# A change to a kernel

A Trainium2 kernel in Tile for eight cores. Each change is traced through the code before it is run; then its result is given, and at the end why.

## The inputs

From the reference program:

~~~python
D_MODEL = 1024
BATCH = 1
SEQ = 256
DEPTH = 2
CONV_DIM = 512
CONV_WIDTH = 31
SB_HEADS = 8
SB_HEAD_DIM = 64
SB_DIM = SB_HEADS * SB_HEAD_DIM
SB_BLOCK = 128
GLA_HEADS = 4
GLA_DK = 128
GLA_DV = 128
GLA_KDIM = GLA_HEADS * GLA_DK
GLA_VDIM = GLA_HEADS * GLA_DV
GLA_GATE_RANK = 16
GLA_GATE_TAU = 16.0
GLA_CHUNK = 64
N_BRANCH = 3
IN_SIZES = (2 * CONV_DIM, 3 * SB_DIM, GLA_KDIM, GLA_KDIM, GLA_VDIM, GLA_VDIM, GLA_GATE_RANK, N_BRANCH * D_MODEL)
IN_COLS = 2 * CONV_DIM + 3 * SB_DIM + 2 * GLA_KDIM + 2 * GLA_VDIM + GLA_GATE_RANK + N_BRANCH * D_MODEL
D_FF = 2816
N_EXPERTS = 8
TOP_K = 2
D_FF_EXPERT = 3584
N_ADA = 6
EPS = 1e-6
kernel_name = 'hybrid_gated_conv_stickbreak_gla_moe'
_drawn_inputs = setup_float32
def setup_float32(seed: int = 0) -> dict:
    key = jax.random.key(0)
    ks = iter(jax.random.split(key, 40))
    def nrm(shape, scale):
        return jax.random.normal(next(ks), shape, jnp.float32) * scale
    def gain(shape):
        return 1.0 + nrm(shape, 0.02)
    L = DEPTH
    ND = (DEPTH + 1) // 2
    NM = DEPTH // 2
    return {
        'x': nrm((BATCH, SEQ, D_MODEL), 1.0),
        'c': nrm((BATCH, D_MODEL), 1.0),
        'ada_w': nrm((L, D_MODEL, N_ADA * D_MODEL), 0.5 * D_MODEL ** -0.5),
        'ada_b': nrm((L, N_ADA * D_MODEL), 0.02),
        'mix_pre_g': gain((L, D_MODEL)),
        'mix_post_g': gain((L, D_MODEL)),
        'ffn_pre_g': gain((L, D_MODEL)),
        'ffn_post_g': gain((L, D_MODEL)),
        'w_in': nrm((L, D_MODEL, IN_COLS), D_MODEL ** -0.5),
        'gla_a2': nrm((L, GLA_GATE_RANK, GLA_KDIM), GLA_GATE_RANK ** -0.5),
        'gla_a_b': nrm((L, GLA_KDIM), 0.02),
        'conv_dw': nrm((L, CONV_WIDTH, CONV_DIM), CONV_WIDTH ** -0.5),
        'conv_dw_b': nrm((L, CONV_DIM), 0.02),
        'conv_ln_g': gain((L, CONV_DIM)),
        'conv_ln_b': nrm((L, CONV_DIM), 0.02),
        'gla_norm_g': gain((L, GLA_VDIM)),
        'w_conv_out': nrm((L, CONV_DIM, D_MODEL), CONV_DIM ** -0.5),
        'w_sb_out': nrm((L, SB_DIM, D_MODEL), SB_DIM ** -0.5),
        'w_gla_out': nrm((L, GLA_VDIM, D_MODEL), GLA_VDIM ** -0.5),
        'w_o': nrm((L, D_MODEL, D_MODEL), D_MODEL ** -0.5),
        'ffn_w_gate': nrm((ND, D_MODEL, D_FF), D_MODEL ** -0.5),
        'ffn_w_up': nrm((ND, D_MODEL, D_FF), D_MODEL ** -0.5),
        'ffn_w_down': nrm((ND, D_FF, D_MODEL), D_FF ** -0.5),
        'router_w': nrm((NM, D_MODEL, N_EXPERTS), D_MODEL ** -0.5),
        'moe_w_gate': nrm((NM, N_EXPERTS, D_MODEL, D_FF_EXPERT), D_MODEL ** -0.5),
        'moe_w_up': nrm((NM, N_EXPERTS, D_MODEL, D_FF_EXPERT), D_MODEL ** -0.5),
        'moe_w_down': nrm((NM, N_EXPERTS, D_FF_EXPERT, D_MODEL), D_FF_EXPERT ** -0.5),
    }
def setup_float32(seed=0):
    import zlib
    import numpy as np
    out = dict(_drawn_inputs(seed))
    spreads = {}
    factors = {'mix_post_g': 2.83,
     'ffn_post_g': 4.062,
     'gla_a_b': 8.0,
     'conv_dw_b': 4.358,
     'conv_ln_g': 3.386,
     'gla_norm_g': 8.0}
    for name, (base, spread) in spreads.items():
        noise = np.random.default_rng([zlib.crc32(name.encode()), seed]).standard_normal(out[name].shape)
        drawn = base * np.exp(spread * noise) if base else spread * noise
        out[name] = __import__('jax').numpy.asarray(drawn.astype(out[name].dtype))
    for name, factor in factors.items():
        out[name] = (out[name] * factor).astype(out[name].dtype)
    return out
def setup_inputs():
    return {k: jnp.asarray(v).astype(jnp.bfloat16) for k, v in setup_float32(0).items()}
~~~

## The kernel

This version passes the check below. Parts that the changes do not touch are left out, as marked.

~~~python
from concourse import mybir
import concourse.bass as bass
F32 = mybir.dt.float32
BF = mybir.dt.bfloat16
H16 = mybir.dt.float16
AF = mybir.ActivationFunctionType
OP = mybir.AluOpType
AXL = mybir.AxisListType
AX = ("core_a", "core_b", "hbm")
HD = ("core_a", "core_b")
G8 = [list(range(8))]
EPS = 1e-6
# ... lines 13 to 40 left out
def kernel(tc, ins, outs):
    nc = tc.nc
    V, A, P, PE = nc.vector, nc.scalar, nc.gpsimd, nc.tensor
# ... lines 44 to 52 left out
    wk = wk_cm.__enter__()
    def ps(name, dt=F32, w=512):
        return psp.tile([128, w], dt, name=name, tag="bank")
# ... lines 56 to 59 left out
    def after(r, *qs):
        for q in qs:
            tc.add_manual_dep(r.ins, q.ins.name, dep, reason="order")
        return r
    def busy(n, r):
        pw = ps("warm")
        for _ in range(n):
            r = after(PE.matmul(pw[:, 0:256], lhsT=idh[:], rhs=iof[:].rearrange("p a s -> p (a s)"), start=True, stop=True), r)
        return r
    def ACT(o, i, f, **kw):
        r = A.activation(o, i, f, **kw)
        if f in (AF.Exp, AF.Ln, AF.Tanh) and phase[0] is not None:
            tc.add_manual_dep(r.ins, phase[0].ins.name, dep, reason="table phase")
            phase[1].append(r)
        return r
    def set_phase(nm):
        p = A.preload_act_table_set(nm)
# ... lines 77 to 79 left out
    def sigmoid(o, x):
        V.tensor_scalar_max(o, x, -80.0)
        ACT(o, o, AF.Exp, scale=-1.0)
        ACT(o, o, AF.Ln, bias=1.0)
        ACT(o, o, AF.Exp, scale=-1.0)
# ... lines 85 to 88 left out
    def rsqrt(o, i, eps, scale=1.0):
        ACT(o, i, AF.Ln, bias=eps, scale=scale)
        ACT(o, o, AF.Exp, scale=-0.5)
# ... lines 92 to 97 left out
    onesf = cst.tile([128, 128], F32, name="onesf")
    V.memset(onesf[:], 1.0)
# ... lines 100 to 102 left out
    P.affine_select(out=idf[:], in_=onesf[:], pattern=[[-1, 128]], compare_op=OP.is_equal, fill=0.0, base=0, channel_multiplier=1)
    idb = cst.tile([128, 128], BF, name="idb")
    V.tensor_copy(idb[:], idf[:])
    idh = cst.tile([128, 128], H16, name="idh")
    V.tensor_copy(idh[:], idf[:])
    msk = cst.tile([128, 128], F32, name="msk")
    P.affine_select(out=msk[:], in_=onesf[:], pattern=[[1, 128]], compare_op=OP.is_gt, fill=0.0, base=0, channel_multiplier=-1)
    mneg = cst.tile([128, 128], BF, name="mneg")
    V.tensor_scalar(mneg[:], msk[:], 30000.0, -30000.0, OP.mult, OP.add)
# ... lines 112 to 118 left out
    P.affine_select(out=mg[:], in_=onesf[:], pattern=[[1, 128]], compare_op=OP.is_ge, fill=0.0, base=0, channel_multiplier=-1)
# ... lines 120 to 133 left out
    selt = cst.tile([16, 128], F32, name="selt")
    V.tensor_copy(selt[:], pst[0:16, 0:128])
# ... lines 136 to 170 left out
    flight, budget, gate, lastmm = [], [6.0], [None], [None]
    sync_dep = mybir.DependencyInfo(mybir.DependencyClass.Sync, mybir.DependencyReason.DATA)
    def LD(out, in_):
        r = nc.sync.dma_start(out=out, in_=in_)
        if gate[0] is not None:
            tc.add_manual_dep(r.ins, gate[0].ins.name, sync_dep, reason="load window")
        if phase[0] is not None:
# ... lines 178 to 189 left out
    def block(kind):
        if kind == "a":
            return wp.tile([128, 7168], BF, name="blka", tag="blka", bufs=5)
        return wp.tile([128, 5120], BF, name="blkb", tag="blkb", bufs=4)
    def part(b, o, *dims):
        n = 1
        for q in dims:
            n *= q
        v = b[:, o:o + n]
        if len(dims) == 2:
            return v.rearrange("p (a f) -> p a f", a=dims[0])
        return v.rearrange("p (a c f) -> p a c f", a=dims[0], c=dims[1])
    def load_ada(l):
        adaw[l] = part(block("a"), 0, 8, 768)
# ... lines 204 to 207 left out
    def load_mixer(l):
# ... lines 209 to 211 left out
        d["a"], d["b"] = block("a"), block("b")
        d["na"] = d["nb"] = 0
        def mk(nm, shape):
# ... lines 215 to 221 left out
            return part(d[w], d["n" + w] - n, *shape[1:])
        d["mk"] = mk
        d["ag"] = mk("wag", [128, 8, 128])
        LD(d["ag"][:, :, 0:64], dyn(w, 0, 64, 64))
        LD(d["ag"][:, :, 64:128], dyn(w, 512, 64, 64))
    def load_mixer_lr(l):
        w, d, mk = ins["w_in"][l], W[l], W[l]["mk"]
        d["lr"] = mk("wlr", [128, 8, 80])
        LD(d["lr"][:, :, 0:64], dyn(w, 4096, 64, 64))
        LD(d["lr"][:, :, 64:80], w[:, 4608:4624].rearrange("(k p) f -> p k f", p=128))
    def load_mixer_k(l):
        w, d, hd, mk = ins["w_in"][l], W[l], pid // 2, W[l]["mk"]
        d["gk"] = mk("wgk", [128, 8, 128])
        LD(d["gk"][:], w[:, bass.ds(hd * 128 + 3072, 128)].rearrange("(k p) f -> p k f", p=128))
        d["gq"] = mk("wgq", [128, 8, 128])
        LD(d["gq"][:], w[:, bass.ds(hd * 128 + 2560, 128)].rearrange("(k p) f -> p k f", p=128))
        d["qk"] = mk("wqk", [128, 8, 128])
        LD(d["qk"][:, :, 0:64], dyn(w, 1024, 64, 64))
        LD(d["qk"][:, :, 64:128], dyn(w, 1536, 64, 64))
    def load_mixer_v(l):
        w, d, hd, mk = ins["w_in"][l], W[l], pid // 2, W[l]["mk"]
        d["v"] = mk("wv", [128, 8, 192])
        LD(d["v"][:, :, 0:64], dyn(w, 2048, 64, 64))
        LD(d["v"][:, :, 64:128], dyn(w, 3584, 64, 64))
        oth = hd * 256 + 64 - pid * 64
        LD(d["v"][:, :, 128:192], w[:, bass.ds(nc.snap(oth + 3584, min_val=3584, max_val=4032), 64)].rearrange("(k p) f -> p k f", p=128))
    def load_gates(l, cs=(0, 1, 2)):
        w, d = ins["w_in"][l], W[l]
        if 0 in cs:
            d["gt"] = d["mk"]("wgt", [128, 8, 3, 128])
        for c in cs:
            LD(d["gt"][:, :, c, :], dyn(w, 4624 + 1024 * c, 128, 128))
    def load_outs(l):
        d = W[l]
        d["co"] = d["mk"]("wco", [128, 8, 128])
        src = ins["w_conv_out"][l].rearrange("(r c) f -> c r f", c=64)
        LD(d["co"][0:64], src)
        LD(d["co"][64:128], src)
        d["sg"] = d["mk"]("wsg", [128, 8, 128])
        LD(d["sg"][0:64], ins["w_sb_out"][l].rearrange("(r c) f -> c r f", c=64))
        LD(d["sg"][64:128], ins["w_gla_out"][l].rearrange("(r c) f -> c r f", c=64))
        d["o"] = d["mk"]("wo", [128, 8, 128])
        LD(d["o"][:], ins["w_o"][l].rearrange("(k p) f -> p k f", p=128))
    def load_ffn(n):
        d = W[0]
        if n == "gate":
            d["fa"] = block("a")
        if n != "down":
            d[n] = part(d["fa"], 2816 * (n == "up"), 8, 352)
            LD(d[n][:], ins["ffn_w_" + n][0].rearrange("(k p) f -> p k f", p=128))
            return
        d["down"] = part(block("b"), 0, 3, 1024)
        wd = ins["ffn_w_down"][0]
        LD(d["down"][:, 0:2, :], wd[0:256].rearrange("(k p) f -> p k f", p=128))
        LD(d["down"][0:96, 2, :], wd[256:352])
    MOE = []
    def load_gu(e, b=None, halves=(0, 1)):
        if 0 in halves:
            gu = part(block("a") if b is None else b, 0, 8, 896)
        else:
            gu = GU[e]
        one = e if isinstance(e, int) else bass.ds(e, 1)
        flat = lambda w: w if isinstance(e, int) else w.rearrange("o k f -> (o k) f")
        sg = flat(ins["moe_w_gate"][0, one]).rearrange("(k p) f -> p k f", p=128)
        su = flat(ins["moe_w_up"][0, one]).rearrange("(k p) f -> p k f", p=128)
        for h in halves:
            ks = slice(4 * h, 4 * h + 4)
            LD(gu[:, ks, 0:448], sg[:, ks, :])
            LD(gu[:, ks, 448:512], su[:, ks, 384:448])
            LD(gu[:, ks, 512:896], su[:, ks, 0:384])
        if isinstance(e, int):
# ... lines 293 to 304 stand in the diff
            DN[e] = dn
        return dn
    GU, DN = [None] * 8, [None] * 8
    load_ada(0)
    small_loads()
    load_mixer(0)
    load_mixer_lr(0)
    load_mixer_k(0)
    load_mixer_v(0)
    load_gates(0)
    load_outs(0)
    vec = cst.tile([128, 84], F32, name="vec")
    prt = ps("rowsA_ps", BF, 128)
    PE.transpose(prt[:, 0:20], rowsA[:], idb[0:20, 0:20])
    V.tensor_copy(vec[:, 64:84], prt[:, 0:20])
    cT = vec[:, 64:72]
    ce = cst.tile([128, 8], F32, name="ce")
    ce_i = ACT(ce[:], cT, AF.Exp, scale=-1.0)
    cond = cst.tile([128, 8], F32, name="cond")
    sig_mul(cond[:], ce[:], cT)
    chl = cst.tile([128, 8, 2], H16, name="chl")
    V.tensor_copy(chl[:, :, 0], cond[:])
    chl_i = V.tensor_tensor(chl[:, :, 1], cond[:], chl[:, :, 0], OP.subtract)
    def gather(ev, mine, pattern, kind="repeat"):
        with tc.collective(replica_groups=G8, shared_outs=[ev], sems=1) as cc:
            (r,) = cc.sems
            inc = cc.remote_dma_broadcast_einops(ev, mine, remote_sem=r, **{kind: pattern})
            cc.wait_inc(r, inc, acquire=[ev])
    def gather2(ev, mine, pattern, kind="repeat"):
        with tc.collective(replica_groups=G8, shared_outs=list(ev), sems=len(ev)) as cc:
            inc = [cc.remote_dma_broadcast_einops(e, m, remote_sem=q, **{kind: pattern}) for e, m, q in zip(ev, mine, cc.sems)]
            for e, i, q in zip(ev, inc, cc.sems):
                cc.wait_inc(q, i, acquire=[e])
    a2f = cst.tile([16, 2, 128], F32, name="a2f")
    def late_vectors():
        V.tensor_copy(rows2[0:70, 64:128], rows2[0:70, 0:64])
        prt2 = ps("rows2_ps", BF, 128)
        PE.transpose(prt2[:, 0:70], rows2[0:70, :], idb[0:70, 0:70])
        PE.transpose(prt2[:, 70:72], rows3[:], idb[0:2, 0:2])
        vec2 = cst.tile([128, 72], F32, name="vec2")
        V.tensor_copy(vec2[:], prt2[:, 0:72])
        hvec2 = cst.tile([128, 72], F32, name="hvec2")
        hv_i.append(V.tensor_scalar_mul(hvec2[:], vec2[:], 0.5))
        gng = cst.tile([128, 2], F32, name="gng")
        V.tensor_scalar_mul(gng[:], vec2[:, 68:70], 0.5 * float(128 ** 0.5))
        after(V.tensor_copy(a2f[:], a2b[:]), hv_i[0])
        return vec2, hvec2, gng
    hv_i = []
    ADA0, late, hc_i = [], [None], [None]
    MOD = [None, None]
    def ada(l):
        pm = ps(f"ada_ps{l}")
        for j in range(6):
            for k in range(8):
                PE.matmul(pm[:, 2 * j:2 * j + 2], lhsT=adaw[l][:, k, 128 * j:128 * j + 128], rhs=chl[:, k, :], start=(k == 0), stop=(k == 7))
        m0 = wk.tile([128, 6], F32, name=f"m0_{l}")
        V.reduce_sum(m0[:], pm[:, 0:12].rearrange("p (j t) -> p j t", t=2), axis=AXL.X)
        V.tensor_add(m0[:], m0[:], vec[:, 72 + 6 * l:78 + 6 * l])
        mod = cst.tile([128, 8, 6], F32, name=f"mod{l}")
        gather(mod[:], m0[:], "R p f -> S p R f")
        MOD[l] = mod
    def modulations(l):
        later = []
        m = MOD[l][:].rearrange("p r f -> p (r f)")
        d = {}
        d["shm"] = m[:, 0:8]
        d["shf"] = m[:, 24:32]
        g = lambda i: vec[:, 16 * i + 8 * l:16 * i + 8 * l + 8]
        for nm, sc, gi in (("am", 8, 0), ("af", 32, 2)):
            t = cst.tile([128, 8], F32, name=f"{nm}{l}")
            ADA0.append(V.scalar_tensor_tensor(t[:], m[:, sc:sc + 8], 1.0, g(gi), OP.add, OP.mult))
# ... lines 376 to 389 left out
    vec2, hvec2, gng = late_vectors()
# ... lines 391 to 401 left out
    after(ACT(xq[:, 0, :], xt[:, 0, :], AF.Square, accum_out=ss[:, 0:1]), ce_i)
    r = V.scalar_tensor_tensor(xq[:, 1, :], xt[:, 1, :], 1.0, xt[:, 1, :], OP.mult, OP.mult, accum_out=ss[:, 1:2])
    after(r, chl_i, hv_i[0])
# ... lines 405 to 410 left out
    hT = wk.tile([128, 2, 8, 4, 32], H16, name="hT", tag="hT", bufs=2)
# ... lines 412 to 417 left out
    PE.matmul(prs[:, 0:256], lhsT=onesf[:], rhs=rsd[:].rearrange("p j t -> p (j t)"), start=True, stop=True)
    rsb = wk.tile([128, 256], F32, name="rsb", tag="t1k", bufs=14)
    A.copy(rsb[:], prs[:, 0:256])
# ... lines 421 to 424 left out
    A.copy(X[:], pxo[:, 0:256].rearrange("p (k t) -> p k t", k=8))
    mod_i = modulations(0)
    for k in range(8):
        o, i = hT[:, k // 4, :, k % 4, :], xT[:, k, :].rearrange("p (r t) -> p r t", r=8)
        if k % 3 == 1:
            ACT(o, i, AF.Identity, scale=MOD[0]["am"][:, k:k + 1], bias=MOD[0]["shm"][:, k:k + 1])
        else:
            r = V.tensor_scalar(o, i, MOD[0]["am"][:, k:k + 1], MOD[0]["shm"][:, k:k + 1], OP.mult, OP.add)
            if k == 6:
                for q in mod_i:
                    after(q, r)
    def sub_norm(y, gp, a32, sh, l, nm):
# ... lines 437 to 440 left out
        def total(dst, a, b):
            return PE.matmul(dst[:, 0:32 * (b - a)], lhsT=onesf[:], rhs=sr[:, a:b].rearrange("p i t -> p (i t)"), start=True, stop=True)
        r = P.tensor_tensor(v[:, 3], X[:], X[:], OP.mult)
        if nm != "f0":
            tc.add_manual_dep(r.ins, hc_i[0].ins.name, dep, reason="behind the rows")
# ... lines 446 to 450 left out
        after(fold(4, 3, slice(0, 8)), late[0])
        total(pX, 4, 5)
        sX = wk.tile([128, 32], F32, name="sX", tag="sX")
        A.copy(sX[:], pX[:, 0:32])
# ... lines 455 to 458 left out
        for i, yp in enumerate(y):
# ... lines 460 to 465 left out
            if len(y) == 1:
                after(f, r)
            else:
                after(r, f)
            PE.matmul(pn[:, 0:32], lhsT=onesf[:], rhs=sr[:, i], start=(i == 0), stop=(i == len(y) - 1))
# ... lines 471 to 478 left out
        ACT(lg[:], pn[:, 0:32], AF.Ln, bias=epst[:, 1:2])
        ACT(rs[:], lg[:], AF.Exp, scale=-0.5)
        ACT(rq[:], lg[:], AF.Exp, scale=-1.0)
# ... lines 482 to 484 left out
        V.tensor_tensor(s2[:], pA[:, 32:64], rs[:], OP.mult)
        V.tensor_tensor(s3[:], s3[:], sX[:], OP.add)
        V.tensor_tensor(s2[:], s2[:], s3[:], OP.add)
        s3_i = V.tensor_scalar_max(s2[:], s2[:], 0.0)
        rs2 = wk.tile([128, 32], F32, name="rs2", tag="rs", bufs=2)
        rsqrt(rs2[:], s2[:], epst[:, 1:2])
        P.tensor_tensor(xa[:], xa[:], bc_mid(rs[:], 8), OP.mult)
        P.tensor_tensor(yg[:], yg[:], bc_mid(rs[:], 8), OP.mult)
        P.tensor_tensor(X[:], X[:], yg[:], OP.add)
        after(V.tensor_tensor(xa[:], xa[:], Xa[:], OP.add), s3_i)
        ho = cst.tile([128, 256], H16, name="ho", tag="ho", bufs=2)
        hv = ho[:].rearrange("p (k t) -> p k t", k=8)
        for q in (slice(0, 4), slice(4, 8)):
            V.tensor_tensor(xa[:, q], xa[:, q], bc_mid(rs2[:], 4), OP.mult)
            gate[0] = V.tensor_tensor(hv[:, q], xa[:, q], bc_last(sh[:, q], 32), OP.add)
        if nm != "m1":
            return None, ho
        h32 = cst.tile([128, 8, 32], F32, name="h32", tag="h32")
        V.tensor_tensor(h32[:], xa[:], bc_last(sh, 32), OP.add)
        return h32, ho
    def gather_h(hp):
        ho = hp[1]
        hh = wk.tile([128, 2, 8, 4, 32], H16, name="hT", tag="hT", bufs=2)
        gather2([hh[:, i].rearrange("p r k t -> p r (k t)") for i in range(2)], [ho[:, 128 * i:128 * i + 128] for i in range(2)], "R p f -> S p R f")
        return hh
    def mixer(l, hT):
        d = W[l]
        def proj(name, wt, M):
            pt = ps(name)
            pv = pt[0:M, 0:256].rearrange("p (r t) -> p r t", r=8)
            for k in range(8):
                lastmm[0] = PE.matmul(pv, lhsT=wt[:, k, :], rhs=hT[:, k // 4, :, k % 4, :], start=(k == 0), stop=(k == 7))
            return pt
        def wt(nm, shape, dt=F32, bufs=1):
            n = 1
            for q in shape[1:]:
                n *= q
            sh = {"hc": "pt", "me": "pr2"}.get(nm)
            if sh:
                return wk.tile(shape, dt, name=nm, tag=sh)
            if dt == F32 and n <= 256:
                return wk.tile(shape, dt, name=nm, tag="t1k", bufs=14)
            return wk.tile(shape, dt, name=nm, tag=nm, bufs=bufs)
        set_phase("exp_and_others")
        plr = proj(f"plr{l}", d["lr"], 80)
        if l:
            load_gu(1)
            load_dn(0, (0,))
        glr = wt("glr", [16, 256])
        A.copy(glr[:], plr[64:80, 0:256])
        tl = wt("tl", [64, 256])
        ACT(tl[:], plr[0:64, 0:256], AF.Tanh, scale=0.5)
        pag = proj(f"pag{l}", d["ag"], 128)
        tg = wt("tg", [64, 256])
        ACT(tg[:], pag[64:128, 0:256], AF.Tanh, scale=0.5)
        set_phase("natural_log_exp_and_others")
        Y = wt("Y", [128, 158], H16)
        V.memset(Y[0:64, 0:30], 0.0)
        V.scalar_tensor_tensor(Y[0:64, 30:158], tg[:, 0:128], 1.0, pag[0:64, 0:128], OP.add, OP.mult)
        V.scalar_tensor_tensor(Y[64:128, 0:158], tg[:, 98:256], 1.0, pag[0:64, 98:256], OP.add, OP.mult)
        pa = ps(f"pa{l}")
        PE.matmul(pa[:, 0:256], lhsT=a2f[:, l, :], rhs=glr[:], start=True, stop=True)
        gb = vec2[:, 70 + l:71 + l]
        gs = wt("gs", [128, 256])
        V.tensor_scalar(gs[:], pa[:, 0:256], gb, 0.0, OP.add, OP.min)
        gab = wt("gab", [128, 256])
        ACT(gab[:], pa[:, 0:256], AF.Abs, bias=gb)
        ACT(gab[:], gab[:], AF.Exp, scale=-1.0)
        ACT(gab[:], gab[:], AF.Ln, bias=1.0)
        V.tensor_tensor(gs[:], gs[:], gab[:], OP.subtract)
# ... lines 555 to 561 stand in the diff
        qT = wt("qT", [64, 256], H16)
        A.mul(qT[:], pqk[0:64, 0:256], 0.125)
        kT = wt("kT", [64, 256], H16)
        V.tensor_copy(kT[:], pqk[64:128, 0:256])
        sgg = wt("sgg", [64, 256])
        V.scalar_tensor_tensor(sgg[:], tl[:], 1.0, plr[0:64, 0:256], OP.add, OP.mult)
# ... lines 568 to 577 stand in the diff
        zz(pz, True)
        PE.matmul(pz[:, 256:384], lhsT=kT[:, 128:256], rhs=qT[:, 128:256], start=True, stop=True)
        pgk = proj(f"pgk{l}", d["gk"], 128)
        ki = wt("ki", [128, 256])
        V.tensor_tensor(ki[:], pgk[:, 0:256], ebn[:], OP.mult)
        ke = wt("ke", [128, 4, 64])
        dec = ebp[:].rearrange("p (n c) -> p n c", n=4)[:, :, 63]
        V.tensor_tensor(ke[:], ki[:].rearrange("p (n c) -> p n c", n=4), bc_last(dec, 64), OP.mult)
        pst = ps(f"pst{l}")
        PE.matmul(pst[0:2, 0:256], lhsT=sel[:], rhs=c1[:].rearrange("p a t -> p (a t)"), start=True, stop=True)
        st = wt("st", [2, 256])
        r = V.tensor_copy(st[:], pst[0:2, 0:256])
        gate[0] = r
        if l == 0:
            load_ada(1)
            load_ffn("down")
            load_ffn("gate")
        else:
            load_dn(0, (1,))
            load_gu(2)
            load_gu(3, halves=(0,))
        ste = wt("ste", [16, 256])
        gather(ste[:], st[:], "R p f -> S (R p) f")
        za = wt("za", [128, 384])
        after(ACT(za[:], pz[:, 0:384], AF.Abs), c1_i)
        ACT(za[:], za[:], AF.Exp, scale=-1.0)
        ACT(za[:], za[:], AF.Ln, bias=1.0)
        pgq = proj(f"pgq{l}", d["gq"], 128)
        pkt = ps(f"pkt{l}")
        kef = ke[:].rearrange("p n c -> p (n c)")
        PE.transpose(pkt[:, 0:128], kef[:, 0:128], idf[:])
        PE.transpose(pkt[0:64, 128:256], kef[:, 128:192], idf[:])
        qd = wt("qd", [128, 256])
        V.scalar_tensor_tensor(qd[:], pgq[:, 0:256], float(128 ** -0.5), ebp[:], OP.mult, OP.mult)
        ket = wt("ket", [128, 2, 128])
        A.copy(ket[:, 0, :], pkt[:, 0:128])
        A.copy(ket[0:64, 1, :], pkt[0:64, 128:256])
        nl = wt("nl", [128, 3, 128], H16)
        nlf = nl[:].rearrange("p a t -> p (a t)")
        V.scalar_tensor_tensor(nlf, pz[:, 0:384], 0.0, za[:], OP.max, OP.add)
        for a in (0, 2):
            V.tensor_tensor(nl[:, a, :], nl[:, a, :], msk[:], OP.mult)
        pay = wt("pay", [128, 384], H16)
        hc = wt("hc", [128, 8, 256], H16)
        for j in range(2):
            for i in range(2):
                hc_i[0] = P.tensor_copy(hc[:, 4 * i:4 * i + 4, 128 * j:128 * j + 128].rearrange("p k (r t) -> p k r t", r=4), hT[:, i, 4 * j:4 * j + 4].rearrange("p r k t -> p k r t"))
        psc = ps(f"psc{l}")
        for j in range(2):
# ... lines 627 to 640 stand in the diff
        ACT(msq[:], pb[:, 0:128], AF.Square, scale=1.0 / 512)
# ... lines 642 to 655 stand in the diff
        pds = [pda[:, 0:128], pdb[:, 0:128], pda[:, 128:256]]
        for n in range(3):
            p0 = 64 * (n % 2)
            PE.matmul(pds[n], lhsT=ket[p0:p0 + 64, n // 2, :], rhs=vs[p0:p0 + 64, n // 2, 64:192], start=True, stop=True)
        for n in range(3):
            s = wt(f"S{n}", [128, 128])
            if n == 0:
                V.tensor_copy(s[:], pds[0])
            else:
                S_i = V.scalar_tensor_tensor(s[:], S[-1][:], ebp[:, 64 * n + 63:64 * n + 64], pds[n], OP.mult, OP.add)
            S.append(s)
        pp = ps(f"pp{l}")
        zz(pp, False)
        PE.matmul(pp[:, 0:128], lhsT=idb[:], rhs=mneg[:], start=False, stop=False)
        PE.matmul(pp[:, 0:256], lhsT=nuh[:], rhs=nlf[:, 0:256], start=False, stop=False)
        PE.matmul(pp[:, 128:256], lhsT=noh[:], rhs=nlf[:, 256:384], start=False, stop=True)
        pp2 = ps(f"pp2{l}")
# ... lines 673 to 684 stand in the diff
        osq = wt("osq", [128, 256])
        ors = wt("ors", [64, 256])
        ot = wt("ot", [64, 256])
        po = [ps(f"po{l}{j}") for j in range(2)]
        for j in range(2):
# ... lines 690 to 722 stand in the diff
        pyb, pyg = [[ps(f"{n}{l}{h}") for h in range(2)] for n in ("pyb", "pyg")]
        for r in range(8):
            fl = dict(start=(r == 0), stop=(r == 7))
            PE.matmul(pc0[:, 0:128], lhsT=d["co"][0:64, r, :], rhs=evc[0:64, r, :], **fl)
            PE.matmul(pc1[:, 0:128], lhsT=d["co"][64:128, r, :], rhs=evc[64:128, r, :], **fl)
        ma = wt("ma", [128, 256])
        V.scalar_tensor_tensor(ma[:, 0:128], eg3[0][:, 0:128], 1.0, pc0[:, 0:128], OP.add, OP.mult)
        V.scalar_tensor_tensor(ma[:, 128:256], eg3[0][:, 128:256], 1.0, pc1[:, 0:128], OP.add, OP.mult)
        mb = wt("mb", [128, 256])
        mc = wt("mc", [128, 256])
        m16 = wt("m16", [128, 256], H16)
        for h in range(2):
            cs = slice(128 * h, 128 * h + 128)
            for r in range(8):
                fl = dict(start=(r == 0), stop=(r == 7))
                PE.matmul(pyb[h][:, 0:128], lhsT=d["sg"][0:64, r, :], rhs=ev[0:64, h, r, :], **fl)
                r_ = PE.matmul(pyg[h][:, 0:128], lhsT=d["sg"][64:128, r, :], rhs=ev[64:128, h, r, :], **fl)
            V.scalar_tensor_tensor(mb[:, cs], eg3[1][:, cs], 1.0, pyb[h][:, 0:128], OP.add, OP.mult)
            V.scalar_tensor_tensor(mc[:, cs], eg3[2][:, cs], 1.0, pyg[h][:, 0:128], OP.add, OP.mult)
            V.tensor_add(mb[:, cs], mb[:, cs], ma[:, cs])
            late[0] = V.tensor_add(m16[:, cs], mb[:, cs], mc[:, cs])
# ... lines 744 to 755 stand in the diff
            for r in range(8):
                lastmm[0] = PE.matmul(py[i][:, 0:128], lhsT=d["o"][:, r, :], rhs=me[:, i, r, :], start=(r == 0), stop=(r == 7))
            gate[0] = A.mul(yo[:, 4 * i:4 * i + 4, :], py[i][:, 0:128].rearrange("p (s t) -> p s t", s=4), 0.5)
        ye = wt("ye", [128, 8, 32])
        gather(ye[:], yo[:], "R p S f -> S p R f", kind="rearrange")
        if l == 0:
            load_mixer_lr(1)
            load_mixer_k(1)
        else:
            load_gu(3, halves=(1,))
            load_gu(4, halves=(0,))
            load_dn(2, (0,))
        return ye
    def evac(pt, banks):
        for k in range(8):
            src = banks[k // 2][:, 256 * (k % 2):256 * (k % 2) + 256].rearrange("p (s t) -> p s t", s=8)
            if k % 2:
                gate[0] = V.tensor_scalar_mul(pt[:, :, k, :], src, 0.5)
            else:
                A.mul(pt[:, :, k, :], src, 0.5)
    def exchange(pt, nm):
        pr = wk.tile([128, 2, 8, 128], H16, name="pr", tag="pr2")
        last = lastmm[0]
        gather2([pr[:, i] for i in range(2)], [pt[:, :, 4 * i:4 * i + 4, :].rearrange("p s k t -> p s (k t)") for i in range(2)], "R p S f -> S p R f", kind="rearrange")
        acc = [ps(f"acc_{nm}{i}") for i in range(2)]
        for _ in range(10):
            PE.matmul(acc[0][:, 0:256], lhsT=idh[:], rhs=pt[:, 7], start=True, stop=True)
        for i in range(2):
            for r in range(8):
                lastmm[0] = PE.matmul(acc[i][:, 0:128], lhsT=idh[:], rhs=pr[:, i, r, :], start=(r == 0), stop=(r == 7))
        lastmm[0] = last
        return [a[:, 0:128].rearrange("p (k t) -> p k t", k=4) for a in acc]
    def ffn(hT):
        d = W[0]
        set_phase("exp_and_others")
        act = wk.tile([128, 3, 256], H16, name="act", tag="hs", bufs=2)
        for i, M in enumerate((128, 128, 96)):
            pg, pu = ps(f"fg{i}"), ps(f"fu{i}")
            for pt, wn in ((pg, "gate"), (pu, "up")):
                pv = pt[0:M, 0:256].rearrange("p (r t) -> p r t", r=8)
                for k in range(8):
                    lastmm[0] = PE.matmul(pv, lhsT=d[wn][:, k, 128 * i:128 * i + M], rhs=hT[:, k // 4, :, k % 4, :], start=(k == 0), stop=(k == 7))
            if i == 0:
                load_mixer_v(1)
                load_gates(1)
                load_outs(1)
            e = wk.tile([128, 256], F32, name="fe", tag="th", bufs=2)
            ACT(e[0:M], pg[0:M, 0:256], AF.Tanh, scale=0.5)
            V.scalar_tensor_tensor(e[0:M], e[0:M], 1.0, pg[0:M, 0:256], OP.add, OP.mult)
            late[0] = V.tensor_tensor(act[0:M, i, :], e[0:M], pu[0:M, 0:256], OP.mult)
        banks = [ps(f"fd{b}") for b in range(4)]
        for m in range(8):
            dst = banks[m // 2][:, 256 * (m % 2):256 * (m % 2) + 256]
            for i, M in enumerate((128, 128, 96)):
                lastmm[0] = PE.matmul(dst, lhsT=d["down"][0:M, i, 128 * m:128 * m + 128], rhs=act[0:M, i, :], start=(i == 0), stop=(i == 2))
        pt = wk.tile([128, 8, 8, 32], H16, name="pt", tag="pt", bufs=1)
        evac(pt, banks)
        modulations(1)
        set_phase("natural_log_exp_and_others")
        load_gu(0)
        return exchange(pt, "ffn")
    def route(hl, ho, idle):
        hv = ho[:].rearrange("p (k t) -> p k t", k=8)
        pl = ps("pl")
        for k in range(8):
            PE.matmul(pl[0:32, 0:8], lhsT=hv[:, k, :], rhs=rwb[:, k, :], start=(k == 0), stop=False)
        for k in range(8):
            r = PE.matmul(pl[0:32, 0:8], lhsT=hl[:, k, :], rhs=rwb[:, k, :], start=False, stop=(k == 7))
        idle(r)
# ... lines 825 to 829 left out
        ACT(ex[:], pl[0:32, 0:8], AF.Exp, bias=nm1[:])
        cmb = wk.tile([32, 8], F32, name="cmb")
        den = wk.tile([32, 1], F32, name="den")
        gate[0] = V.scalar_tensor_tensor(cmb[:], pl[0:32, 0:8], mx[:, 1:2], ex[:], OP.is_ge, OP.mult, accum_out=den[:])
# ... lines 834 to 840 left out
        gather(call[:], ct[:], "R p f -> S p R f")
        return call, ct_i
    def token_rows(ho, nm, tag):
        hr = wk.tile([32, 1024], H16, name=nm, tag=tag, bufs=1 + (tag == "th"))
        pr_ = [ps(f"{nm}_ps{i}", H16, 1024) for i in range(2)]
        for k in range(8):
            PE.transpose(pr_[k // 4][0:32, 128 * (k % 4):128 * (k % 4) + 128], ho[:, 32 * k:32 * k + 32], idh[:])
        A.copy(hr[:, 0:512], pr_[0][0:32, 0:512])
        lastmm[0] = V.tensor_copy(hr[:, 512:1024], pr_[1][0:32, 0:512])
        return hr
    def share_rows(hr, nm):
        htok = wk.tile([128, 2, 1024], H16, name=nm, tag="hT", bufs=2)
        with tc.collective(replica_groups=G8, shared_outs=[htok[:]], sems=1) as cc:
            (r,) = cc.sems
            inc = 0
            for j in range(2):
                inc += cc.remote_dma_broadcast_einops(htok[:, j, :], hr[16 * j:16 * j + 16, :], remote_sem=r, repeat="R p f -> S (R p) f")
            cc.wait_inc(r, inc, acquire=[htok[:]])
        return htok
    def moe(h32, ho):
        ET = mybir.EngineType
        INR = "counts are clamped to 1..128, and the offsets are sums of counts of 512 places"
# ... lines 863 to 873 left out
        def zero(r, *ts):
            for t in ts:
                after(PE.matmul(t[:], lhsT=zer[:, 0:128], rhs=zer[:], start=True, stop=True), r)
        call, ct_i = route(hl, ho, lambda r: zero(r, *pgs, *pus))
        def behind(r):
            tc.add_manual_dep(r.ins, ct_i.ins.name, dep, reason="behind the routing")
        xh = wk.tile([128, 256], H16, name="xh")
        behind(V.tensor_copy(xh[:], X[:].rearrange("p k t -> p (k t)")))
# ... lines 882 to 884 left out
        behind(V.tensor_scalar_mul(gow[:], MOD[1]["gf"][:, bass.ds(pid, 1)], 1.0 / 32))
# ... lines 886 to 890 left out
        PE.matmul(pgp[:, 0:128], lhsT=onesf[:], rhs=gdi[:], start=True, stop=True)
        gpr = wk.tile([128, 128], F32, name="gpr")
        A.copy(gpr[:], pgp[:, 0:128])
# ... lines 894 to 898 left out
        gate[0] = xr_i
        load_gu(4, halves=(1,))
        load_dn(2, (1,))
        load_dn(3)
        load_gu(5, wk.tile([128, 7168], BF, name="gu5", tag="gu5"))
# ... lines 904 to 906 left out
        A.copy(rk[:], prk[0:8, 0:256])
        cum = wk.tile([8, 256], F32, name="cum")
        V.tensor_tensor_scan(cum[:], onesf[0:8, 0:1].broadcast_to([8, 256]), mk_[:], 0.0, OP.mult, OP.add)
# ... lines 910 to 920 left out
        V.tensor_scalar(nn[:, 1:2], cum[:, 255:256], -128.0, 0.0, OP.add, OP.max)
        pof = ps("pof")
        PE.matmul(pof[0:8, 0:2], lhsT=msk[0:8, 0:8], rhs=nn[:], start=True, stop=True)
        PE.matmul(pof[0:8, 2:3], lhsT=onesf[0:8, 0:8], rhs=nn[:, 0:1], start=True, stop=True)
        ofs = wk.tile([8, 4], F32, name="ofs")
        V.tensor_copy(ofs[:, 0:3], pof[0:8, 0:3])
        V.tensor_tensor(ofs[:, 1:2], ofs[:, 1:2], ofs[:, 2:3], OP.add)
# ... lines 928 to 930 left out
        PE.matmul(pin[0:1, 24:25], lhsT=nn[:, 1:2], rhs=onesf[0:8, 0:1], start=True, stop=True)
# ... lines 932 to 939 left out
        P.tensor_tensor(gs_[:], gs_[:], cum[:], OP.add)
# ... lines 941 to 952 left out
        def make_G(e, b):
            for j in range(2):
                r = V.tensor_scalar(G[:, j, e, :], iof[:, b, :], posT[:, 8 * j + e:8 * j + e + 1], None, OP.is_equal)
                if e:
                    tc.add_manual_dep(r.ins, ints_i.ins.name, dep, reason="behind the counts")
        def pick(e, phs, dyn_):
            hs = wk.tile([128, 8, 128], BF, name="hs", tag="hs", bufs=2)
            for h in range(2):
                ph = phs[h]
                for k in range(4):
                    for j in range(2):
                        c0 = 512 * h + 128 * k
                        lastmm[0] = mm(ph[:, 128 * k:128 * k + 128], htok[:, j, c0:c0 + 128], G[:, j, e, :], e, dyn_, start=(j == 0), stop=(j == 1))
                dst = hs[:, 4 * h:4 * h + 4, :].rearrange("p k s -> p (k s)")
                A.copy(dst, ph[:])
            return hs
        def gate_up(e, gu, hs, pg, pu, dyn_):
# ... lines 970 to 974 left out
            ACT(th[:], pg[:], AF.Tanh, scale=0.5)
            V.scalar_tensor_tensor(th[:], th[:], 1.0, pg[:], OP.add, OP.mult)
# ... lines 977 to 980 left out
        def down(e, dn, act, pds, off, dyn_):
            for h in range(2):
                pd = pds[h]
                for m in range(4):
                    c0 = 512 * h + 128 * m
                    for i in range(4):
                        mm(pd[:, 128 * m:128 * m + 128], dn[:, i, c0:c0 + 128], act[:, i, :], e, dyn_, start=(i == 0), stop=(i == 3))
# ... lines 988 to 991 left out
                else:
                    A.copy(dst, src)
# ... lines 994 to 1005 left out
        _, cnt = nc.values_load_multi_w_load_instructions(ints[:, 16:24], engines=[ET.PE], min_val=1, max_val=128, skip_runtime_bounds_check_because=INR)
# ... lines 1007 to 1013 left out
        for e in range(8):
            act = gate_up(e, GU[e], hs, pgs[e % 2], pus[e % 2], True)
            if e < 2:
                budget[0] = 30.0
                load_dn(e + 4)
# ... lines 1019 to 1022 left out
            if e == 1:
                _, off = nc.values_load_multi_w_load_instructions(ints[:, 0:8], engines=[ET.Activation, ET.DVE], min_val=0, max_val=512, skip_runtime_bounds_check_because=INR)
            if prev is not None:
                down(e - 1, DN[e - 1], prev, pds, off[e - 1], True)
                if e in (3, 4):
                    load_dn(e + 3)
            if e == 6:
                for c in range(4):
                    dst = (pgs if c < 2 else pus)[0]
                    after(PE.matmul(dst[:, 256 * (c % 2):256 * (c % 2) + 256], lhsT=onesh[:], rhs=r4[:, c, :], start=True, stop=True), lastmm[0])
                for c in range(2):
                    A.copy(bc[:, c, :], (pgs, pus)[c][0][:])
            if e == 7:
                for b in range(4):
# ... lines 1037 to 1039 left out
                    P.tensor_tensor(Sc[:, b, :], Sc[:, b, :], s2_[:], OP.add)
# ... lines 1041 to 1043 left out
        down(7, DN[7], prev, pds, off[7], True)
        over = nc.values_load(ints[:, 24:25], min_val=0, max_val=256)
        ph = phase[0]
        phase[0] = gate[0] = None
        with tc.If(over > 0):
            with tc.For_i(0, 8) as ei:
                _, off1 = nc.values_load_multi_w_load_instructions(ints[:, bass.ds(ei + 8, 1)], engines=[ET.Activation, ET.DVE], min_val=0, max_val=512, skip_runtime_bounds_check_because=INR)
                gu, dn = load_gu(ei), load_dn(ei)
# ... lines 1052 to 1055 left out
                down(0, dn, act, [ps("od0"), ps("od1")], off1[0], False)
# ... lines 1057 to 1061 left out
        for _ in range(6):
            PE.matmul(pyo[0][:], lhsT=zer[:, 0:128], rhs=zer[:], start=True, stop=True)
        with tc.collective(replica_groups=G8, shared_outs=[recv[:]], sems=2) as cc:
            inc = [cc.remote_dma_broadcast_einops(recv[:, i], ys[:, :, 256 * i:256 * i + 256], remote_sem=cc.sems[i], rearrange="R p S f -> S p R f") for i in range(2)]
            for i in range(2):
                cc.wait_inc(cc.sems[i], inc[i], acquire=[recv[:, i]])
        for i in range(2):
            for b in range(2 * i, 2 * i + 2):
                for r in range(8):
                    PE.matmul(pyt[i][:, 128 * (b % 2):128 * (b % 2) + 128], lhsT=recv[:, i, r, 128 * (b % 2):128 * (b % 2) + 128], rhs=idh[:], start=(r == 0), stop=(r == 7))
            A.mul(yt[:, 2 * i:2 * i + 2, :].rearrange("p b f -> p (b f)"), pyt[i][:, 0:256], 0.5)
# ... lines 1073 to 1078 left out
        for j in range(2):
            A.activation(junk[:, j], pyo[j][:, 0:128], AF.Square, scale=1.0 / 32, accum_out=mine[:, 128 + j:129 + j])
# ... lines 1081 to 1083 left out
        gather(fe[:, 0:8, :], mine[:], "R p f -> S p R f")
# ... lines 1085 to 1091 left out
        for j in range(2):
            fv = fe[:, 0:8, 64 * j:64 * j + 64].bitcast(H16)
            if j:
                A.mul(fo1[:], fv, s2[:, j:j + 1])
                V.tensor_tensor(fo[:, j], fo1[:], xv[:, j], OP.add)
            else:
                V.scalar_tensor_tensor(fo[:, j], fv, s2[:, j:j + 1], xv[:, j], OP.mult, OP.add)
            (nc.scalar if j else nc.sync).dma_start(out=ov_[j], in_=fo[:, j].rearrange("p r f -> p (r f)"))
    y = mixer(0, hT)
# ... lines 1101 to 1111 left out
    wk = mo_cm.__enter__()
# ... lines 1113 to 1115 left out
~~~

## The check

Each version is built for the chip and then run in the instruction-level simulator with its race detector on. The run must end, and the outputs must be finite and agree with the reference within bounds. A version can fail by a data race, a semaphore race, a deadlock, NaN or inf, wrong values, a read of memory that it has not written, or a refusal by the build. The simulator fills memory that was never written with NaN and refuses most reads of bytes that still belong to an earlier tile. Tile gives a tile its slot at its first write; tiles of one tag take their slots in the order in which the code first writes them, while other ready work may be reordered; a deadlock over slots is found when the kernel is built.

## Change 1, to the kernel above

~~~diff
--- before.py
+++ after.py
@@ -293,12 +293,12 @@
             GU[e] = gu
         return gu
     def load_dn(e, ps_=(0, 1)):
-        dn = part(block("b"), 0, 4, 1024) if 0 in ps_ else DN[e]
+        dn = part(block("b"), 0, 4, 1024) if not isinstance(e, int) or DN[e] is None else DN[e]
         wd = ins["moe_w_down"][0, e] if isinstance(e, int) else ins["moe_w_down"][0, bass.ds(e, 1)].rearrange("o k f -> (o k) f")
         if 0 in ps_:
             LD(dn[:, 0:2, :], wd[0:256].rearrange("(k p) f -> p k f", p=128))
+        if 1 in ps_:
             (V if isinstance(e, int) and e in (1, 2) else P).memset(dn[0:64, 3, :], 0.0)
-        if 1 in ps_:
             LD(dn[:, 2, :], wd[256:384])
             LD(dn[64:128, 3, :], wd[384:448])
         if isinstance(e, int):
@@ -555,7 +555,7 @@
         b16 = wt("b16", [128, 256])
         V.tensor_tensor_scan(b16[:], smk[:], gs[:], 0.0, OP.mult, OP.add)
         ebp = wt("ebp", [128, 256])
-        ACT(ebp[:], b16[:], AF.Exp, scale=1.0 / 16)
+        ebp_i = ACT(ebp[:], b16[:], AF.Exp, scale=1.0 / 16)
         ebn = wt("ebn", [128, 256])
         ACT(ebn[:], b16[:], AF.Exp, scale=-1.0 / 16)
         pqk = proj(f"pqk{l}", d["qk"], 128)
@@ -568,10 +568,11 @@
         pc = ps(f"pc{l}")
         for j in range(31):
             PE.matmul(pc[:, 0:128], lhsT=DG[l][:, j, :], rhs=Y[:, j:j + 128], start=(j == 0), stop=(j == 30))
-        c1 = wt("c1", [128, 2, 128])
+        c1 = wk.tile([128, 2, 128], F32, name="c1", tag="c1")
         cb = vec2[:, 62 + l:63 + l]
         ACT(c1[:, 0, :], pc[:, 0:128], AF.Identity, bias=cb)
         c1_i = ACT(c1[:, 1, :], pc[:, 0:128], AF.Square, bias=cb)
+        after(ebp_i, c1_i)
         pz = ps(f"pz{l}")
         def zz(dst, stop):
             PE.matmul(dst[:, 0:256], lhsT=kT[:, 0:128], rhs=qT[:], start=True, stop=stop)
@@ -627,14 +628,17 @@
             PE.matmul(psc[:, 128 * j:128 * j + 128], lhsT=ki[:, 128 * j:128 * j + 128], rhs=qd[:, 128 * j:128 * j + 128], start=True, stop=True)
         sc = wt("sc", [128, 2, 128])
         V.tensor_tensor(sc[:], psc[:, 0:256].rearrange("p (j c) -> p j c", j=2), bc_mid(mg[:], 2), OP.mult)
-        pvv = ps(f"pvv{l}")
+        pvv = [ps(f"pvv{l}{j}") for j in range(2)]
+        vs = wt("vs", [128, 2, 192])
+        pb = ps(f"pb{l}")
         for j in range(2):
             for k in range(8):
-                PE.matmul(pvv[:, 192 * j:192 * j + 192], lhsT=hc[:, k, 128 * j:128 * j + 128], rhs=d["v"][:, k, :], start=(k == 0), stop=(k == 7))
-        vs = wt("vs", [128, 2, 192])
-        A.copy(vs[:], pvv[:, 0:384].rearrange("p (j f) -> p j f", j=2))
-        pb = ps(f"pb{l}")
-        PE.matmul(pb[:, 0:256], lhsT=selt[:], rhs=ste[:], start=True, stop=True)
+                r = PE.matmul(pvv[j][:, 0:192], lhsT=hc[:, k, 128 * j:128 * j + 128], rhs=d["v"][:, k, :], start=(k == 0), stop=(k == 7))
+                if j and not k:
+                    after(r, pb_i)
+            A.copy(vs[:, j, :], pvv[j][:, 0:192])
+            if not j:
+                pb_i = after(PE.matmul(pb[:, 0:256], lhsT=selt[:], rhs=ste[:], start=True, stop=True), r)
         dd = wt("dd", [128, 128])
         V.scalar_tensor_tensor(dd[:], pb[:, 0:128], -1.0 / 512, c1[:, 0, :], OP.mult, OP.add)
         msq = wt("msq", [128, 128])
@@ -642,14 +646,21 @@
         V.scalar_tensor_tensor(msq[:], pb[:, 128:256], 1.0 / 512, msq[:], OP.mult, OP.subtract)
         V.tensor_scalar_max(msq[:], msq[:], 0.0)
         rsqrt(msq[:], msq[:], epst[:, 0:1])
-        V.tensor_tensor(dd[:], dd[:], msq[:], OP.mult)
+        V.scalar_tensor_tensor(dd[:], dd[:], vec2[:, 64 + l:65 + l], msq[:], OP.mult, OP.mult)
+        le = wt("le", [128, 128])
+        le_i = V.tensor_scalar(le[:], dd[:], vec2[:, 66 + l:67 + l], -80.0, OP.add, OP.max)
+        ACT(le[:], le[:], AF.Exp, scale=-1.0)
+        ACT(le[:], le[:], AF.Ln, bias=1.0)
+        ACT(le[:], le[:], AF.Exp, scale=-1.0)
         pgs_ = [None] * 3
-        def gate_mm(c, ks=range(8)):
+        def gate_mm(c, ks=range(8), behind=None):
             if 0 in ks:
                 pgs_[c] = ps(f"pg{l}{c}")
             pv = pgs_[c][:, 0:256].rearrange("p (r t) -> p r t", r=8)
             for k in ks:
-                PE.matmul(pv, lhsT=d["gt"][:, k, c, :], rhs=hT[:, k // 4, :, k % 4, :], start=(k == 0), stop=(k == 7))
+                r = PE.matmul(pv, lhsT=d["gt"][:, k, c, :], rhs=hT[:, k // 4, :, k % 4, :], start=(k == 0), stop=(k == 7))
+                if behind is not None:
+                    after(r, behind)
         gate_mm(0, range(3))
         S = []
         pda, pdb = ps(f"pda{l}"), ps(f"pdb{l}")
@@ -673,12 +684,6 @@
         PE.matmul(pp2[:, 0:128], lhsT=kT[:, 128:256], rhs=qT[:, 128:256], start=True, stop=False)
         PE.matmul(pp2[:, 0:128], lhsT=idb[:], rhs=mneg[:], start=False, stop=False)
         PE.matmul(pp2[:, 0:128], lhsT=nuh[:], rhs=nlf[:, 256:384], start=False, stop=True)
-        le = wt("le", [128, 128])
-        V.tensor_scalar(dd[:], dd[:], vec2[:, 64 + l:65 + l], vec2[:, 66 + l:67 + l], OP.mult, OP.add)
-        after(V.tensor_scalar_max(le[:], dd[:], -80.0), S_i)
-        ACT(le[:], le[:], AF.Exp, scale=-1.0)
-        ACT(le[:], le[:], AF.Ln, bias=1.0)
-        ACT(le[:], le[:], AF.Exp, scale=-1.0)
         att = wt("att", [128, 384], H16)
         ACT(att[:, 0:256], pp[:, 0:256], AF.Exp)
         ACT(att[:, 256:384], pp2[:, 0:128], AF.Exp)
@@ -690,33 +695,33 @@
             PE.matmul(po[j][:, 0:128], lhsT=vs[:, j, 64:192], rhs=sc[:, j, :], start=True, stop=False)
         for n in range(1, 4):
             c0 = 64 * (n % 2)
-            PE.matmul(po[n // 2][:, c0:c0 + 64], lhsT=S[n - 1][:], rhs=qd[:, 64 * n:64 * n + 64], start=False, stop=(n % 2 == 1))
+            po_i = PE.matmul(po[n // 2][:, c0:c0 + 64], lhsT=S[n - 1][:], rhs=qd[:, 64 * n:64 * n + 64], start=False, stop=(n % 2 == 1))
         vsb = wt("vsb", [128, 2, 64], H16)
         V.tensor_copy(vsb[:], vs[:, :, 0:64])
         pso = ps(f"pso{l}")
-        PE.matmul(pso[0:64, 0:256], lhsT=vsb[:, 0, :], rhs=att[:, 0:256], start=True, stop=False)
+        after(PE.matmul(pso[0:64, 0:256], lhsT=vsb[:, 0, :], rhs=att[:, 0:256], start=True, stop=False), po_i)
         PE.matmul(pso[0:64, 128:256], lhsT=vsb[:, 1, :], rhs=att[:, 256:384], start=False, stop=True)
-        V.tensor_copy(pay[0:64, 0:256], pso[0:64, 0:256])
+        r = after(V.scalar_tensor_tensor(pay[:, 256:384], dd[:], vec2[:, 66 + l:67 + l], le[:], OP.add, OP.mult), S_i)
+        after(V.tensor_copy(pay[0:64, 0:256], pso[0:64, 0:256]), r)
         for j in range(2):
             cs = slice(128 * j, 128 * j + 128)
             ACT(osq[:, cs], po[j][:, 0:128], AF.Square)
             pon = ps(f"pon{l}{j}")
-            PE.matmul(pon[0:64, 0:128], lhsT=onesf[:, 0:64], rhs=osq[:, cs], start=True, stop=True)
+            pon_i = PE.matmul(pon[0:64, 0:128], lhsT=onesf[:, 0:64], rhs=osq[:, cs], start=True, stop=True)
             V.scalar_tensor_tensor(ot[:, cs], po[j][0:64, 0:128], gng[0:64, l:l + 1], sgg[:, cs], OP.mult, OP.mult)
             rsqrt(ors[:, cs], pon[0:64, 0:128], epst[0:64, 2:3])
             gate[0] = V.tensor_tensor(pay[64:128, cs], ot[:, cs], ors[:, cs], OP.mult)
-        V.tensor_tensor(pay[:, 256:384], le[:], dd[:], OP.mult)
         evc = wk.tile([128, 8, 128], H16, name="evc", tag="evc")
         ev = wk.tile([128, 2, 8, 128], H16, name="ev", tag="ev")
         gather2([evc[:], ev[:, 0], ev[:, 1]], [pay[:, 256:384], pay[:, 0:128], pay[:, 128:256]], "R p f -> S p R f")
         if l == 0:
             load_ffn("up")
         else:
-            load_dn(1, (0,))
+            load_dn(1, (1,))
         set_phase("exp_and_others")
         eg3 = [wt(f"eg{c}", [128, 256]) for c in range(3)]
         for c in range(3):
-            gate_mm(c, range(0 if c else 3, 8))
+            gate_mm(c, range(0 if c else 3, 8), pon_i)
             ACT(eg3[c][:], pgs_[c][:, 0:256], AF.Tanh, scale=0.5)
         set_phase("natural_log_exp_and_others")
         pc0, pc1 = ps(f"pc0{l}"), ps(f"pc1{l}")
@@ -744,12 +749,14 @@
         me = wt("me", [128, 2, 8, 128], H16)
         py = [ps(f"py{l}{i}") for i in range(2)]
         busy(8, r_)
-        for _ in range(10):
-            gate[0] = PE.matmul(py[0][:, 0:256], lhsT=idh[:], rhs=m16[:], start=True, stop=True)
+        for q in range(10):
+            r_ = PE.matmul(py[0][:, 0:256], lhsT=idh[:], rhs=m16[:], start=True, stop=True)
+            if not q:
+                gate[0] = r_
         if l == 0:
             load_mixer(1)
         else:
-            load_dn(1, (1,))
+            load_dn(1, (0,))
         gather2([me[:, i] for i in range(2)], [m16[:, 128 * i:128 * i + 128] for i in range(2)], "R p f -> S p R f")
         yo = wt("yo", [128, 8, 32])
         for i in range(2):
~~~

### Trace

1. The hunks in order.
 - `load_dn`: block choice now tests `DN[e] is None`; the `memset` of `dn[0:64, 3, :]` moves to part 1 (tag `blkb`, 4 slots).
 - `ebp_i` names the Exp that writes `ebp`; `c1` leaves tag `t1k` for its own tag `c1`; `after(ebp_i, c1_i)`.
 - `pvv` becomes two banks with `pb` between them; `vs` gets two copies.
 - `dd`, `le` are refolded and moved ahead of `S`; `gate_mm` gains `behind`.
 - The old `le` block goes.
 - `pso` waits on `po_i`; the conv payload is written before the `pso` copy; gate matmuls wait on `pon_i`; expert 1 loads part 1, then part 0.
 - `gate[0]` becomes the first of ten filler matmuls.

2. Does each `load_dn` call find one block? Expert 0: `(0,)` sees None and takes a block, then `DN[e] = dn`; `(1,)` reuses it. Expert 1: `(1,)` comes first, takes the block, does the memset and loads `wd[256:384]` and `wd[384:448]`; `(0,)` reuses it and loads rows 0 to 255. Expert 2: `(0,)`, then `(1,)` in `moe`. Experts 3 to 7 load both parts in one call. In the `For_i`, `ei` is no int, so `not isinstance(e, int)` short-circuits before `DN[ei]`. Every call pair covers `dn[:, 0:2]`, `dn[:, 2]`, `dn[0:64, 3]` and `dn[64:128, 3]` before `down(e, ...)`, so no unwritten byte is read.

3. `blkb` order: mixer 0, ffn down, mixer 1, dn0, dn1, dn2, dn3. This order is unchanged, because dn1's first write still comes after dn0's and before dn2's. dn1 is the fifth and can take mixer 0's slot, whose readers finished a layer earlier. Its first write is now a VectorE memset, which waits for nothing current.

4. Is `after(ebp_i, c1_i)` a cycle? `ebp` is traced before `c1_i`, and both are on ScalarE. `c1_i` reads `pc` and `cb`; `pc` reads `DG[l]` and `Y`; `Y` reads `tg` and `pag`. None reads `ebp`. Lines building `DG` are not printed, but it feeds the conv, upstream of the gate.

5. Is it a cycle through slots? `t1k` first writes go `glr, tl, tg, gs, gab, b16, ebp, ebn, sgg, ...`. Had `c1` stayed (n = 256, so `t1k`), its first write would have to follow `ebp`'s, while `ebp` waited on `c1_i`: a deadlock. `tag="c1"` removes exactly that. `sgg` sits after `ebp` in `t1k`, so `plr`'s bank is held until after `c1_i`. Banks from the mixer's start are `plr, pag, pa, pqk, pc`: five. With the eight physical banks, `pc` need not wait for `plr`. How many buffers `psp` has is not printed. `pag`, `pa` and `pqk` release through `Y`, `gs`, `gab`, `qT`, `kT`, and only `sgg` is behind `ebp`.

6. `c1` at layer 1 reuses the tag: its layer 0 readers are the `pst` matmul and the `dd` operation, both long done. The tile is 1 KiB per partition times the pool's default `bufs`, which is not printed, so the SBUF total cannot be formed; growth is small.

7. PSUM order around `pvv`: `pvv0` first write, `pb`, `pvv1`. Trip j=0: eight matmuls into columns 0 to 191 of `pvv0`, copy to `vs[:, 0]`, then `pb` after the k=7 matmul. Trip j=1: k=0 waits on `pb_i`, set in trip 0. `pb` needs `ste`, whose gather depends on `st`, `c1` and `pst`, not on `pvv`. Each bank holds its own group, so a `start` clears nobody else. `vs` is written over 2 by 192 columns, the full shape. Live banks here are about `psc, pvv0, pb, pvv1`, all releasable without later work.

8. Arithmetic: old `dd*msq`, then `dd*g + b`, then `max(-80)`, then the product with the sigmoid. New: `dd*g*msq`; `le = max(dd + b, -80)`; payload `(dd + b)*le`. These agree. Operands are fp32 `[128, 1]` pointers from `vec2`, one immediate, and SBUF tensors starting at partition 0, so they are legal. `le` is allocated before its Exp and is still read only by the payload operation.

9. Removed waits: `after(max, S_i)` went, and `S_i` now precedes the payload operation instead. `S_i` is bound in the n=1 and n=2 trips of the `S` loop, which runs before that line. The payload depends on `le`, `dd` and `S`; the `pso` copy follows it. None of `le`, `dd` or `S` depends on `pso`.

10. `t1k` pressure: at `ors` the tiles that may still be needed are `sgg, qd, sc, dd, le, S0, S1, S2, osq, ot, ors`, 11 of 14. `ebp` is not tied down: its readers end at `S2`. Taking a free slot rather than a fixed rotation, `S1` finds one, since `glr, tl, tg, gs, gab, b16, ebn, ki, ke, st, ste` have no late readers. `le` moved from after `S2` to before `S0`, and its inputs (`dd`, `msq`) do not need `S`.

11. `pso` after `po_i`: `po_i` is the n=3 matmul, needing `S[2]` and `qd`. Code order of first writes is `po0, po1, pso, pon0, pon1`, matching the edge. `pon_i` ends as the j=1 value, needing `osq` from `po1`. Could the held gate bank block it? `pg0` is opened by `gate_mm(0, range(3))` and held; at `pon1` the live set is `pg0, po0, po1, pso, pon0, pon1`, six. `pg1` and `pg2` first write after `pon_i`, also in tag order. The partly summed `pg0` has its bank to itself, so its flags survive; k=3 onward adds with `start=False`.

12. All new `after` edges join instructions of one engine: PE with PE, VectorE with VectorE, ScalarE with ScalarE. Data crossing engines still goes through tile accesses that Tile orders.

13. `gate[0]` on the first filler only opens the loads earlier. That filler reads `m16` whole, so it already follows `late[0]`. `load_mixer(1)` writes a fresh `blka` tile, whose slot release Tile orders. For layer 1, `load_dn(1, (0,))` writes `dn[:, 0:2]`, disjoint from part 1.

14. Collectives: `gather2` still takes three pieces of `pay`; columns 256 to 383 on all partitions, and 0 to 255 on both halves, are written first. Semaphore counts are unchanged.

15. Weighing: no failing place was found. The riskiest new access is the Exp into `ebp` held behind the later-traced `c1_i`, closed by `c1 = wk.tile([128, 2, 128], F32, name="c1", tag="c1")`. What remains is 1 KiB or so of SBUF and slot counts in lines not printed. The forecast is that the version passes.

Verdict before the run: it passes the check (chance of passing: 84 in 100).

### Result

The version passed the check.

## Why change 1 passed

A near version deadlocked:

~~~text
concourse.bass_interp.DeadlockException: Deadlock detected!
Core 0, ins I-494, InstActivation from kernel.py::70 deadlocked waiting for instruction I-546, InstActivation from kernel.py::70 to start in instruction I-494
Core 0, ins I-496, InstActivation from kernel.py::70 deadlocked waiting for instruction I-494, InstActivation from kernel.py::70 to start in instruction I-496
Core 0, ins I-511, InstTensorScalarPtr from kernel.py::567 deadlocked waiting for instruction I-496, InstActivation from kernel.py::70 to start in instruction I-511
[cut]
~~~

From that version to this one:

~~~diff
--- before.py
+++ after.py
@@ -569,5 +569,5 @@
         for j in range(31):
             PE.matmul(pc[:, 0:128], lhsT=DG[l][:, j, :], rhs=Y[:, j:j + 128], start=(j == 0), stop=(j == 30))
-        c1 = wt("c1", [128, 2, 128])
+        c1 = wk.tile([128, 2, 128], F32, name="c1", tag="c1")
         cb = vec2[:, 62 + l:63 + l]
         ACT(c1[:, 0, :], pc[:, 0:128], AF.Identity, bias=cb)
~~~

The place most likely to break is `after(ebp_i, c1_i)`: the Exp that fills `ebp`, traced early, must now follow the later Square that fills `c1[:, 1, :]`. By data this is sound: `c1_i` reads `pc` and `cb`, and `pc` comes from `DG[l]` and `Y`, with no printed path back to `ebp`.

Slots decide it. `wt` sends any F32 tile with `n <= 256` to `tag="t1k"`, and `c1` has 2 × 128 = 256. The stated rule of the checker is that tiles of one tag are first written in code order. In `t1k` that order is `ebp, ebn, sgg, c1`, so `c1` would follow `ebp` while `ebp` followed `c1_i`. `tag="c1"` takes `c1` out of that order, leaving only the forward edge.

The near version differs in that line alone. Its message fits the ring: I-494, likely the `ebp` Exp, waits for I-546, likely `c1_i`; I-496, likely the `ebn` Exp, waits for I-494; I-511, an InstTensorScalarPtr from line 567, which is the `sgg` write, waits for I-496. The link from `c1` back to `sgg` lies in the cut part, but the one line that differs does nothing except take `c1` out of `t1k`, so that link is what closes the ring.

The trace in hindsight. Step 5 decided it: it gave the `t1k` order and said that `tag="c1"` removes the deadlock, which the near version's message bears out. Step 4 rightly cleared the data path first. Recounted: `c1` is 256 columns, 1 KiB per partition; the list in step 10 holds 11 names.

Step 4 rested on the unprinted building of `DG`, step 5 on the unprinted buffer count of `psp`, step 6 on unprinted default `bufs`, and step 10 on a guess that slots are taken as they fall free. The pass settles these doubts for the checker: space sufficed and no ring over slots or banks remained. It settles nothing about the chip.

To carry over. When an added order edge makes a tile's first write wait for a write to a tile that the code first writes later, check whether the two output tiles share a pool tag: first writes in code order then point the other way and close a ring.
